# A change to a kernel

A Trainium2 kernel in Tile for eight cores. Each change is traced through the code before it is run; then its result is given, and at the end why.

## The inputs

From the reference program:

~~~python
D_MODEL = 2048
BATCH = 1
SEQ = 512
DEPTH = 1
MEM_LEN = 256
HEAD_DIM = 128
N_CONV_GROUPS = 4
CONV_W = N_CONV_GROUPS * HEAD_DIM
CONV_K = 31
N_FOX_HEADS = 8
FOX_W = N_FOX_HEADS * HEAD_DIM
N_MEM_HEADS = 4
MEM_W = N_MEM_HEADS * HEAD_DIM
MIX_W = CONV_W + FOX_W + MEM_W
Q_BLOCK = 128
EPS = 1e-6
FORGET_BIAS_INIT = 2.0
SPLITS = (
    CONV_W,
    2 * CONV_W,
    3 * CONV_W,
    3 * CONV_W + FOX_W,
    3 * CONV_W + 2 * FOX_W,
    3 * CONV_W + 3 * FOX_W,
    3 * CONV_W + 3 * FOX_W + N_FOX_HEADS,
    3 * CONV_W + 4 * FOX_W + N_FOX_HEADS,
    3 * CONV_W + 4 * FOX_W + N_FOX_HEADS + MEM_W,
)
D_IN = 3 * CONV_W + 4 * FOX_W + N_FOX_HEADS + 2 * MEM_W
kernel_name = "hybrid_conformer_fox_memory_layer"
_drawn_inputs = setup_float32
def setup_float32(seed: int = 0) -> dict:
    key = jax.random.key(0)
    ks = jax.random.split(key, 16)
    n = jax.random.normal
    f32 = jnp.float32
    return {
        "x": n(ks[0], (BATCH, SEQ, D_MODEL), f32),
        "mem": n(ks[1], (BATCH, MEM_LEN, D_MODEL), f32),
        "norm_g": 1.0 + 0.05 * n(ks[2], (DEPTH, D_MODEL), f32),
        "mem_norm_g": 1.0 + 0.05 * n(ks[3], (DEPTH, D_MODEL), f32),
        "w_in": n(ks[4], (DEPTH, D_MODEL, D_IN), f32) * D_MODEL ** -0.5,
        "b_f": FORGET_BIAS_INIT + 0.1 * n(ks[5], (DEPTH, N_FOX_HEADS), f32),
        "conv_w": n(ks[6], (DEPTH, CONV_K, CONV_W), f32) * CONV_K ** -0.5,
        "conv_b": 0.02 * n(ks[7], (DEPTH, CONV_W), f32),
        "conv_ln_g": 1.0 + 0.05 * n(ks[8], (DEPTH, CONV_W), f32),
        "conv_ln_b": 0.02 * n(ks[9], (DEPTH, CONV_W), f32),
        "w_conv_pw": n(ks[10], (DEPTH, CONV_W, CONV_W), f32) * CONV_W ** -0.5,
        "w_mem_kv": n(ks[11], (DEPTH, D_MODEL, 2 * MEM_W), f32) * D_MODEL ** -0.5,
        "w_out": n(ks[12], (DEPTH, MIX_W, D_MODEL), f32) * MIX_W ** -0.5,
        "final_g": 1.0 + 0.05 * n(ks[13], (D_MODEL,), f32),
    }
def setup_float32(seed=0):
    import zlib
    import numpy as np
    out = dict(_drawn_inputs(seed))
    spreads = {}
    factors = {'norm_g': 2.746,
     'mem_norm_g': 8.0,
     'b_f': 52.72,
     'conv_b': 7.977,
     'conv_ln_g': 5.575,
     'conv_ln_b': 36.416}
    for name, (base, spread) in spreads.items():
        noise = np.random.default_rng([zlib.crc32(name.encode()), seed]).standard_normal(out[name].shape)
        drawn = base * np.exp(spread * noise) if base else spread * noise
        out[name] = __import__('jax').numpy.asarray(drawn.astype(out[name].dtype))
    for name, factor in factors.items():
        out[name] = (out[name] * factor).astype(out[name].dtype)
    return out
def setup_inputs():
    return {k: jnp.asarray(v).astype(jnp.bfloat16) for k, v in setup_float32(0).items()}
~~~

## The kernel

This version passes the check below.

~~~python
from concourse import mybir
import concourse.bass as bass
from concourse.libnrt import PhysicalAddress, get_dma_mask_from_physical, logical_to_physical_core_id
BF = mybir.dt.bfloat16
F32 = mybir.dt.float32
I32 = mybir.dt.int32
ALU = mybir.AluOpType
ACTF = mybir.ActivationFunctionType
AX = mybir.AxisListType
ET = mybir.EngineType
EPS = 1e-6
AXES = ("core_a", "core_b", "hbm")
GROUPS = [list(range(8))]
D = 2048
FAR = 1e30
QSCALE = 128.0 ** -0.5
def input_shard_spec():
    return {
        "x": (None, None, AXES),
        "mem": (None, None, AXES),
        "norm_g": (None, AXES),
        "mem_norm_g": (None, AXES),
        "conv_w": (None, None, AXES),
        "conv_b": (None, AXES),
        "w_mem_kv": (None, None, AXES),
        "w_out": (None, None, AXES),
        "final_g": (AXES,),
    }
def kernel(tc, ins, outs):
    nc = tc.nc
    out = outs[0]
    V, A, P, T, SP = nc.vector, nc.scalar, nc.gpsimd, nc.tensor, nc.sync
    SYNC = mybir.DependencyInfo(mybir.DependencyClass.Sync, mybir.DependencyReason.DATA)
    with (
        tc.sbuf_pool(name="sb", bufs=1) as sb,
        tc.sbuf_pool(name="wk", bufs=2) as wk,
        tc.psum_pool(name="pp", bufs=2) as pp,
        tc.psum_pool(name="pm", bufs=4) as pm,
        tc.psum_pool(name="pz", bufs=1) as pz,
        tc.manual_schedule(engines={ET.PE, ET.DVE, ET.Activation, ET.Pool}),
    ):
        def st(shape, dt, name):
            return sb.tile(shape, dt, name=name, tag=name)
        def pmt(shape, dt, name):
            return pm.tile(shape, dt, name=name, tag="pm")
        xT = [st([128, 8, 512], BF, f"xT{i}") for i in range(2)]
        s_all = st([128, 8, 4], F32, "s_all")
        s_mem = st([128, 8, 2], F32, "s_mem")
        memT = [st([128, 8, 256], BF, f"memT{i}") for i in range(2)]
        u_all = st([128, 4, 64], BF, "u_all")
        cg_all = st([128, 4, 64], BF, "cg_all")
        f_all = st([128, 8, 2], BF, "f_all")
        kv_all = st([128, 8, 256], BF, "kv_all")
        mq_all = st([128, 8, 64], BF, "mq_all")
        yf_all = [st([128, 8, 128], BF, f"yf_all{i}") for i in range(4)]
        yc_all = st([128, 4, 8, 64], BF, "yc_all")
        ym_all = st([128, 4, 8, 64], BF, "ym_all")
        z_all = [st([128, 8, 256], BF, f"z_all{b}") for b in range(4)]
        zq = [st([128, 8, 4], BF, f"zq{b}") for b in range(4)]
        shared = [*xT, *xT, s_all, f_all, s_mem, *memT, u_all, cg_all, kv_all, mq_all, *yf_all, yc_all, ym_all, *z_all, *zq]
        xr = st([128, 4, 256], BF, "xr")
        gg = st([128, 4], BF, "gg")
        for i in range(2):
            SP.dma_start(out=xr[:, 2 * i:2 * i + 2, :], in_=ins["x"][0, i * 256:(i + 1) * 256, :].rearrange("(b p) c -> p b c", p=128))
            if i == 0:
                SP.dma_start(out=gg[:, 0:2], in_=ins["norm_g"][0, :].rearrange("(k p) -> p k", p=128))
        mr = st([128, 2, 256], BF, "mr")
        pida = A.partition_id()
        pid = SP.partition_id()
        w_in = ins["w_in"]
        late, late2, late3, late4 = [], [], [], []
        def wslice(dst, col, n):
            return SP.dma_start(out=dst, in_=w_in[0, :, bass.ds(col, n)].rearrange("(j p) c -> p j c", p=128))
        def whalf(eng, dst, col, n, kk):
            return eng.dma_start(out=dst[:, kk::2, :], in_=w_in[0, :, bass.ds(col, n)].rearrange("(r k p) c -> k p r c", k=2, p=128)[kk])
        def wt(n, name):
            return st([128, 16, n], BF, name)
        w_ab, w_q, w_k, w_v = wt(128, "w_ab"), wt(128, "w_q"), wt(128, "w_k"), wt(130, "w_v")
        w_cg, w_kv, w_mq, w_fg = wt(64, "w_cg"), wt(128, "w_kv"), wt(128, "w_mq"), wt(128, "w_fg")
        w_o = wt(256, "w_o")
        w_pw = st([128, 4, 512], BF, "w_pw")
        cw = st([128, 64], BF, "cw")
        gf = st([128, 256], BF, "gf")
        bf_t = st([128, 1], BF, "bf_t")
        cb_t = st([64, 1], BF, "cb_t")
        lng = st([128, 8], BF, "lng")
        V.memset(cw[:], 0.0)
        fc = st([128, 2, 8], BF, "fc")
        whalf(A, w_ab[:, :, 0:64], pida * 64, 64, 0)
        whalf(A, w_ab[:, :, 64:128], pida * 64 + 512, 64, 0)
        first = [whalf(SP, w_q[:], pid * 128 + 1536, 128, 0)]
        first.append(SP.dma_start(out=fc[:], in_=w_in[0, bass.ds(pid * 256, 256), 4608:4616].rearrange("(k p) c -> p k c", p=128)))
        second = [whalf(SP, w_k[:], pid * 128 + 2560, 128, 0),
                  whalf(SP, w_v[:, :, 0:128], pid * 128 + 3584, 128, 0)]
        third = [whalf(SP, w_ab[:, :, 0:64], pid * 64, 64, 1),
                 whalf(SP, w_ab[:, :, 64:128], pid * 64 + 512, 64, 1),
                 SP.dma_start(out=cw[0:31, :], in_=ins["conv_w"][0, :, :]),
                 whalf(SP, w_q[:], pid * 128 + 1536, 128, 1)]
        late.append(whalf(SP, w_k[:], pid * 128 + 2560, 128, 1))
        late.append(SP.dma_start(out=gg[:, 2:4], in_=ins["mem_norm_g"][0, :].rearrange("(k p) -> p k", p=128)))
        late.append(SP.dma_start(out=mr[:], in_=ins["mem"][0, :, :].rearrange("(b p) c -> p b c", p=128)))
        late.append(whalf(SP, w_v[:, :, 0:128], pid * 128 + 3584, 128, 1))
        late.append(SP.dma_start(out=cb_t[:], in_=ins["conv_b"][0, :].rearrange("(c o) -> c o", o=1)))
        late.append(wslice(w_cg[:], pid * 64 + 1024, 64))
        late.append(SP.dma_start(out=bf_t[:], in_=ins["b_f"][0:1, bass.ds(pid, 1)].to_broadcast([128, 1])))
        late.append(SP.dma_start(out=lng[:, 0:4], in_=ins["conv_ln_g"][0, :].rearrange("(p c) -> p c", c=4)))
        late.append(SP.dma_start(out=lng[:, 4:8], in_=ins["conv_ln_b"][0, :].rearrange("(p c) -> p c", c=4)))
        for kk, group in enumerate((late, late2)):
            group.append(SP.dma_start(out=w_kv[:, kk::2, :], in_=ins["w_mem_kv"][0, :, :].rearrange("(r k p) c -> k p r c", k=2, p=128)[kk]))
        late2.append(whalf(SP, w_mq[:], pid * 128 + 5640, 128, 0))
        late2.append(whalf(SP, w_mq[:], pid * 128 + 5640, 128, 1))
        late2.append(wslice(w_fg[:], pid * 128 + 4616, 128))
        late3.append(SP.dma_start(out=w_pw[:], in_=ins["w_conv_pw"][0, :, :].rearrange("(p c) o -> p c o", c=4)))
        late4.append(SP.dma_start(out=w_o[:, 0:4, :], in_=ins["w_out"][0, 0:512, :].rearrange("(p r) c -> p r c", r=4)))
        for i, n in ((4, 4), (8, 8)):
            late4.append(SP.dma_start(out=w_o[:, i:i + n, :], in_=ins["w_out"][0, i * 128:(i + n) * 128, :].rearrange("(j p) c -> p j c", p=128)))
        late4.append(SP.dma_start(out=gf[:], in_=ins["final_g"][:].rearrange("(o c) -> o c", o=1).to_broadcast([128, 256])))
        def after(group, ev, why):
            for i in group:
                tc.add_manual_dep(i.ins, ev.ins.name, SYNC, reason=why)
        ident = st([128, 128], BF, "ident")
        P.memset(ident[:], 0.0)
        P.affine_select(out=ident[:], in_=ident[:], pattern=[[-1, 128]], compare_op=ALU.not_equal,
                        fill=1.0, base=0, channel_multiplier=1)
        cmask = st([128, 128], BF, "cmask")
        P.memset(cmask[:], 0.0)
        P.affine_select(out=cmask[:], in_=cmask[:], pattern=[[-1, 128]], compare_op=ALU.is_ge,
                        fill=FAR, base=0, channel_multiplier=1)
        onesf = st([128, 128], F32, "onesf")
        V.memset(onesf[:], 1.0)
        ones_m = st([128, 128], BF, "ones_m")
        V.memset(ones_m[:], 1.0)
        U4 = [st([128, 544], BF, f"U4{g}") for g in range(2)]
        V.memset(U4[0][:], 0.0)
        warm = st([128, 1], F32, "warm")
        A.activation(warm[:], onesf[:, 0:1], ACTF.Sqrt)
        gT = st([128, 4], F32, "gT")
        V.tensor_copy(gT[:, 0:2], gg[:, 0:2])
        with tc.collective(replica_groups=GROUPS, shared_outs=[t[:] for t in shared], sems=len(shared) - 5) as cc:
            sems = list(cc.sems)
            def together(*sends):
                sem = sems.pop(0)
                inc = sum(cc.remote_dma_broadcast_einops(dst, src, remote_sem=sem, **kw) for dst, src, kw in sends)
                cc.wait_inc(sem, inc, acquire=[dst for dst, _, _ in sends])
            def bcast(dst, src, **kw):
                together((dst, src, kw))
            ALL = dict(repeat="R p f -> S p R f")
            BLK = dict(repeat="R p c f -> S p c R f")
            ROWS = dict(rearrange="R (a b) (S f) -> S (R a) b f", sizes={"a": 16, "b": 4, "f": 64})
            ssq = st([128, 6], F32, "ssq")
            sqj = st([128, 256], BF, "sqj")
            xg = [st([128, 512], BF, f"xg{kk}") for kk in range(2)]
            ps_t = {(kk, h): pmt([128, 2, 128], BF, f"ps_t{kk}{h}") for kk in range(2) for h in range(2)}
            xev = []
            def xput(kk, h):
                xev.append(V.tensor_scalar(xg[kk][:, h * 256:(h + 1) * 256], ps_t[kk, h][:].rearrange("p b f -> p (b f)"),
                                gT[:, kk:kk + 1], None, ALU.mult))
                more = [(s_all[:].bitcast(I32), ssq[:, 0:4].bitcast(I32), ALL)] if (kk, h) == (0, 1) else []
                together(*more, (xT[kk][:, :, h * 256:(h + 1) * 256], xg[kk][:, h * 256:(h + 1) * 256], ALL))
            def xtr(kk, h):
                for b in (2 * h, 2 * h + 1):
                    T.transpose(ps_t[kk, h][:, b - 2 * h, :], xr[:, b, kk * 128:(kk + 1) * 128], ident[:])
            ps_wm = pz.tile([128, 512], F32, name="ps_wm", tag="pz1")
            def pe_warm(n):
                for i in range(n):
                    T.matmul(ps_wm[:], lhsT=ones_m[:], rhs=U4[0][:, 0:512], start=True, stop=True)
            pe_warm(3)
            xtr(0, 0)
            xtr(0, 1)
            pe_warm(7)
            for b in range(2):
                A.activation(sqj[:], xr[:, b, :], ACTF.Square, accum_out=ssq[:, b:b + 1])
            xput(0, 0)
            after(first, xev[-1], "x goes first")
            sqk = st([128, 256], BF, "sqk")
            for b in range(2, 4):
                V.tensor_tensor_reduce(out=sqk[:], in0=xr[:, b, :], in1=xr[:, b, :], scale=1.0, scalar=0.0,
                                       op0=ALU.mult, op1=ALU.add, accum_out=ssq[:, b:b + 1])
            V.memset(U4[1][:], 0.0)
            xput(0, 1)
            after(second, xev[-1], "x goes first")
            ones32 = st([1, 512], F32, "ones32")
            V.memset(ones32[:], 1.0)
            id32 = st([128, 128], F32, "id32")
            V.tensor_copy(id32[:], ident[:])
            e4 = st([128, 32], BF, "e4")
            for t in range(4):
                V.tensor_copy(e4[32 * t:32 * t + 32, :], ident[32 * t:32 * t + 32, 32 * t:32 * t + 32])
            def mm(ps, w, src, lo, hi):
                for i in range(lo, hi):
                    kk, r = i // 8, i % 8
                    T.matmul(ps, lhsT=w[:, 2 * r + kk, :], rhs=src[kk][:, r, :], start=(i == 0), stop=(i == 15))
            def proj(w, name, lo=0, hi=16, ps=None):
                if ps is None:
                    ps = pp.tile([128, 512], F32, name=name, tag="pp")
                mm(ps[:], w, xT, lo, hi)
                return ps
            ps_ab = [pz.tile([128, 256], F32, name=f"ps_ab{h}", tag=f"pz{h}") for h in range(2)]
            def abmm(kk, h):
                for r in range(8):
                    T.matmul(ps_ab[h][:], lhsT=w_ab[:, 2 * r + kk, :], rhs=xT[kk][:, r, h * 256:(h + 1) * 256],
                             start=(kk == 0 and r == 0), stop=(kk == 1 and r == 7))
            ps_q = [pp.tile([128, 256], F32, name=f"ps_q{h}", tag="pp") for h in range(2)]
            def qmm(kk, h):
                for r in range(8):
                    T.matmul(ps_q[h][:], lhsT=w_q[:, 2 * r + kk, :], rhs=xT[kk][:, r, h * 256:(h + 1) * 256],
                             start=(kk == 0 and r == 0), stop=(kk == 1 and r == 7))
            ps_v = [pmt([128, 2, 129], F32, f"ps_v{hb}") for hb in range(2)]
            ps_R = pmt([128, 512], F32, "ps_R")
            ps_k = pmt([128, 512], F32, "ps_k")
            def vproj(b, kk):
                for r in range(8):
                    T.matmul(ps_v[b // 2][:, b % 2, :], lhsT=xT[kk][:, r, b * 128:(b + 1) * 128],
                             rhs=w_v[:, 2 * r + kk, 0:129], start=False, stop=(kk == 1 and b % 2 == 1 and r == 7))
            abmm(0, 0)
            xtr(1, 0)
            xtr(1, 1)
            for ps in ps_v:
                T.matmul(ps[:].rearrange("p b f -> p (b f)"), lhsT=ones_m[:], rhs=U4[0][:, 0:258], start=True, stop=False)
            qmm(0, 0)
            abmm(0, 1)
            qmm(0, 1)
            fs = st([128, 8, 2], BF, "fs")
            A.activation(fs[:], fc[:].rearrange("p k c -> p c k"), ACTF.Copy)
            bcast(f_all[:].rearrange("p r k -> p (r k)").bitcast(I32).rearrange("p (r f) -> p r f", r=8), fs[:].rearrange("p c k -> p (c k)").bitcast(I32),
                  rearrange="R p (S f) -> S p R f", sizes={"f": 1})
            A.activation(w_v[:, :, 128], f_all[:].rearrange("p r k -> p (r k)"), ACTF.Copy)
            xput(1, 0)
            after(third, xev[-1], "x goes first")
            rc = st([128, 4], F32, "rc")
            V.reduce_sum(rc[:, 0:4], s_all[:].rearrange("p r f -> p f r"), axis=AX.X)
            V.tensor_scalar(rc[:, 0:4], rc[:, 0:4], 1.0 / D, EPS, ALU.mult, ALU.add)
            A.activation(rc[:, 0:4], rc[:, 0:4], ACTF.Sqrt)
            A.activation(warm[:], onesf[:, 0:1], ACTF.Tanh)
            V.reciprocal(rc[:, 0:4], rc[:, 0:4])
            dg = st([128, 2, 4, 128], BF, "dg")
            rcb = st([128, 4], BF, "rcb")
            rcl = st([128, 4], F32, "rcl")
            V.tensor_copy(rcb[:], rc[:])
            V.tensor_tensor(out=rcl[:], in0=rc[:], in1=rcb[:], op=ALU.subtract)
            for i, part in enumerate((rcb, rcl)):
                V.tensor_tensor(out=dg[:, i], in0=ident[:].unsqueeze(1).to_broadcast([128, 4, 128]),
                                in1=part[:].unsqueeze(2).to_broadcast([128, 4, 128]), op=ALU.mult)
            rch = st([128, 4], F32, "rch")
            V.tensor_scalar(rch[:], rc[:], 0.5, None, ALU.mult)
            xput(1, 1)
            after(late, xev[-1], "x goes first")
            for b in range(4):
                P.memset(z_all[b][:, 1:8, :].bitcast(I32), 0)
                P.memset(zq[b][:, 1:8, :].bitcast(I32), 0)
            cbc = st([128, 512], F32, "cbc")
            P.partition_broadcast(cbc[:, 0:8], onesf[0:1, 0:8])
            proj(w_k, "ps_k", 0, 8, ps_k)
            pidt = T.partition_id()
            below = "a core index is below 8, so its quarter is 0 or 1"
            half, flip = [nc.s_assert_within(v >> 2, 0, 1, skip_runtime_bounds_check_because=below) for v in (pidt, 7 - pidt)]
            for b in range(4):
                vproj(b, 0)
            for i in range(2):
                T.matmul(ps_R[:], lhsT=ones_m[:], rhs=dg[:, i].rearrange("p b f -> p (b f)"), start=(i == 0), stop=(i == 1))
            R = st([128, 512], F32, "R")
            A.activation(R[:], ps_R[:], ACTF.Copy)
            idkv = st([128, 384], BF, "idkv")
            V.tensor_copy(idkv[:, 0:128], ident[:])
            cw4 = st([128, 2, 4, 32], BF, "cw4")
            V.tensor_copy(cw4[:], cw[:].rearrange("k (g c) -> k g c", g=2).unsqueeze(2).to_broadcast([128, 2, 4, 32]))
            abmm(1, 0)
            qmm(1, 0)
            abmm(1, 1)
            ps_cw = pz.tile([128, 2, 32], F32, name="ps_cw", tag="pz0")
            for g in range(2):
                T.matmul(ps_cw[:, g, :], lhsT=cw4[:, g, :, :].rearrange("k t c -> k (t c)"), rhs=ident[:, 0:32], start=True, stop=True)
            qmm(1, 1)
            ab = wk.tile([128, 512], F32, name="ab", tag="g")
            th = wk.tile([64, 512], F32, name="th", tag="t")
            u = st([64, 512], BF, "u")
            def gate_a(h):
                sl = slice(h * 256, (h + 1) * 256)
                V.tensor_tensor(out=ab[64:128, sl], in0=ps_ab[h][64:128, :], in1=R[64:128, sl], op=ALU.mult)
                A.activation(th[:, sl], ab[64:128, sl], ACTF.Tanh, scale=0.5)
                V.tensor_tensor(out=ab[0:64, sl], in0=ps_ab[h][0:64, :], in1=R[0:64, sl], op=ALU.mult)
            def gate_b(h):
                sl = slice(h * 256, (h + 1) * 256)
                V.scalar_tensor_tensor(out=u[:, sl], in0=th[:, sl], scalar=1.0, in1=ab[0:64, sl], op0=ALU.add, op1=ALU.mult)
                for g in range(2):
                    for t in range(4):
                        dst, src = U4[g][32 * t:32 * t + 32, h * 256 + 30 - t:h * 256 + 286 - t], u[32 * g:32 * g + 32, sl]
                        if 4 * g + t < 5:
                            V.tensor_copy(dst, src)
                        else:
                            A.activation(dst, src, ACTF.Copy)
            gate_a(0)
            gate_b(0)
            gate_a(1)
            cwT = st([128, 2, 8], F32, "cwT")
            for t in range(4):
                V.tensor_copy(cwT[32 * t:32 * t + 32, :, :], ps_cw[32 * t:32 * t + 32, :, t::4])
            taps = st([128, 16, 32], BF, "taps")
            V.tensor_tensor(out=taps[:], in0=e4[:].unsqueeze(1).to_broadcast([128, 16, 32]),
                            in1=cwT[:].rearrange("p g j -> p (g j)").unsqueeze(2).to_broadcast([128, 16, 32]), op=ALU.mult)
            gate_b(1)
            ps_mt = pz.tile([128, 2, 256], BF, name="ps_mt", tag="pz1")
            proj(w_k, "ps_k", 8, 16, ps_k)
            for kk in range(2):
                for b in range(2):
                    T.transpose(ps_mt[:, kk, b * 128:(b + 1) * 128], mr[:, b, kk * 128:(kk + 1) * 128], ident[:])
            V.tensor_copy(gT[:, 2:4], gg[:, 2:4])
            mg = [st([128, 256], BF, f"mg{kk}") for kk in range(2)]
            for kk in range(2):
                V.tensor_scalar(mg[kk][:], ps_mt[:, kk, :], gT[:, 2 + kk:3 + kk], None, ALU.mult)
            for b in range(2):
                A.activation(sqj[:], mr[:, b, :], ACTF.Square, accum_out=ssq[:, 4 + b:5 + b])
            ps_c = pz.tile([128, 256], F32, name="ps_c", tag="pz0")
            for jj in range(8):
                for h in range(2):
                    for g in range(2):
                        T.matmul(ps_c[h * 64 + g * 32:h * 64 + g * 32 + 32, :], lhsT=taps[:, g * 8 + jj, :],
                                 rhs=U4[g][:, 4 * jj + h * 256:4 * jj + h * 256 + 256], start=(jj == 0), stop=(jj == 7))
            cb32 = st([64, 1], F32, "cb32")
            V.tensor_copy(cb32[:], cb_t[:])
            u_c = st([64, 512], BF, "u_c")
            for h in range(2):
                ev = V.tensor_scalar(u_c[:, h * 256:(h + 1) * 256], ps_c[h * 64:(h + 1) * 64, :], 0.5, cb32[:, 0:1], ALU.mult, ALU.add)
            msem = sems.pop(0)
            whole = dict(remote_sem=msem, repeat="R p f -> S p R f")
            inc = cc.remote_dma_broadcast_einops(s_mem[:].bitcast(I32), ssq[:, 4:6].bitcast(I32), **whole)
            inc += cc.remote_dma_broadcast_einops(memT[0][:], mg[0][:], **whole)
            bcast(u_all[:], u_c[:], **ROWS)
            inc += cc.remote_dma_broadcast_einops(memT[1][:], mg[1][:], **whole)
            cc.wait_inc(msem, inc, acquire=[s_mem[:], memT[0][:], memT[1][:]])
            after(late2, ev, "u goes first")
            qT = st([128, 512], BF, "qT")
            for h in range(2):
                sl = slice(h * 256, (h + 1) * 256)
                V.scalar_tensor_tensor(out=qT[:, sl], in0=ps_q[h][:], scalar=-QSCALE, in1=R[:, sl], op0=ALU.mult, op1=ALU.mult)
            kT = st([128, 512], BF, "kT")
            V.tensor_tensor(out=kT[:], in0=ps_k[:], in1=R[:], op=ALU.mult)
            v_sb = st([128, 4, 128], BF, "v_sb")
            fz = st([128, 4], F32, "fz")
            bf32 = st([128, 1], F32, "bf32")
            V.tensor_copy(bf32[:], bf_t[:])
            ln32 = st([128, 8], F32, "ln32")
            V.tensor_copy(ln32[:], lng[:])
            vproj(0, 1)
            vproj(1, 1)
            for b in range(2):
                A.activation(v_sb[:, b, :], ps_v[0][:, b, 0:128], ACTF.Copy, scale=rch[:, b:b + 1])
            V.tensor_tensor(out=fz[:, 0:2], in0=ps_v[0][:, :, 128], in1=rc[:, 0:2], op=ALU.mult)
            vproj(2, 1)
            vproj(3, 1)
            ps_m = pmt([128, 128], F32, "ps_m")
            for c in range(4):
                T.matmul(ps_m[:, 0:64], lhsT=ones_m[:], rhs=u_all[:, c, :], start=(c == 0), stop=(c == 3))
            ud = st([128, 4, 64], F32, "ud")
            mu = st([128, 64], F32, "mu")
            usq = st([128, 4, 64], BF, "usq")
            V.tensor_tensor(out=fz[:, 2:4], in0=ps_v[1][:, :, 128], in1=rc[:, 2:4], op=ALU.mult)
            V.tensor_scalar(fz[:], fz[:], bf32[:, 0:1], None, ALU.add)
            na = st([128, 4], F32, "na")
            V.scalar_tensor_tensor(out=na[:], in0=fz[:], scalar=-1.0, in1=fz[:], op0=ALU.mult, op1=ALU.min)
            V.tensor_scalar(mu[:], ps_m[:, 0:64], -1.0 / 512, None, ALU.mult)
            V.tensor_tensor(out=ud[:], in0=u_all[:], in1=mu[:].unsqueeze(1).to_broadcast([128, 4, 64]), op=ALU.add)
            V.tensor_tensor(out=usq[:], in0=ud[:], in1=ud[:], op=ALU.mult)
            rm = st([128, 2], F32, "rm")
            V.reduce_sum(rm[:], s_mem[:].rearrange("p r f -> p f r"), axis=AX.X)
            V.tensor_scalar(rm[:], rm[:], 1.0 / D, EPS, ALU.mult, ALU.add)
            ee = st([128, 4], F32, "ee")
            A.activation(ee[:], na[:], ACTF.Exp)
            ln = st([128, 4], F32, "ln")
            A.activation(ln[:], ee[:], ACTF.Ln, bias=1.0)
            A.activation(rm[:], rm[:], ACTF.Ln)
            for b in range(2, 4):
                A.activation(v_sb[:, b, :], ps_v[1][:, b - 2, 0:128], ACTF.Copy, scale=rch[:, b:b + 1])
            lf = st([128, 4], F32, "lf")
            lpb = st([1, 512], F32, "lpb")
            lrow = st([1, 512], F32, "lrow")
            V.scalar_tensor_tensor(out=lf[:], in0=fz[:], scalar=0.0, in1=ln[:], op0=ALU.min, op1=ALU.subtract)
            A.dma_start(out=lpb[0:1, :].rearrange("o (p b) -> o p b", b=4), in_=lf[:, 0:4])
            ps_cg = pp.tile([128, 256], F32, name="ps_cg", tag="pp")
            for i in range(16):
                kk, r = i // 8, i % 8
                for h in range(2):
                    T.matmul(ps_cg[h * 64:(h + 1) * 64, :], lhsT=w_cg[:, 2 * r + kk, :], rhs=xT[kk][:, r, h * 256:(h + 1) * 256],
                             start=(i == 0), stop=(i == 15))
            for c in range(4):
                T.matmul(ps_m[:, 64:128], lhsT=ones_m[:], rhs=usq[:, c, :], start=(c == 0), stop=(c == 3))
            rv = st([128, 64], F32, "rv")
            V.tensor_scalar(rv[:], ps_m[:, 64:128], 1.0 / 512, EPS, ALU.mult, ALU.add)
            A.activation(rv[:], rv[:], ACTF.Ln)
            A.activation(rm[:], rm[:], ACTF.Exp, scale=-0.5)
            rpb = st([1, 256], F32, "rpb")
            A.dma_start(out=rpb[0:1, :].rearrange("o (p b) -> o p b", b=2), in_=rm[:, 0:2])
            A.activation(rv[:], rv[:], ACTF.Exp, scale=-0.5)
            A.activation(lrow[:].rearrange("o (b p) -> o b p", b=4), lpb[:].rearrange("o (p b) -> o b p", b=4), ACTF.Copy)
            cg = st([64, 512], BF, "cg")
            for h in range(2):
                V.tensor_tensor(out=cg[:, h * 256:(h + 1) * 256], in0=ps_cg[h * 64:(h + 1) * 64, :],
                                in1=R[h * 64:(h + 1) * 64, h * 256:(h + 1) * 256], op=ALU.mult)
            csem = sems.pop(0)
            inc = cc.remote_dma_broadcast_einops(cg_all[:], cg[:], remote_sem=csem, **ROWS)
            PT = st([128, 4, 512], BF, "PT")
            nm = st([128, 4], F32, "nm")
            rl = st([128, 4], F32, "rl")
            pes = [None] * 4
            pss = [None] * 4
            def scores(qb):
                n = (qb + 1) * 128
                ps_s = pmt([128, 512], F32, f"ps_s{qb}")
                T.matmul(ps_s[:, 0:n], lhsT=qT[:, qb * 128:n], rhs=kT[:, 0:n], start=True, stop=False)
                T.matmul(ps_s[:, qb * 128:n], lhsT=ident[:], rhs=cmask[:], start=False, stop=True)
                pss[qb] = ps_s
            def soft(qb):
                n = (qb + 1) * 128
                ps_s = pss[qb]
                s_sb = wk.tile([128, 512], F32, name="s_sb", tag="s_sb", bufs=4)
                V.tensor_tensor_reduce(out=s_sb[:, 0:n], in0=cbc[:, 0:n], in1=ps_s[:, 0:n], scale=1.0, scalar=3.0e38,
                                       op0=ALU.add, op1=ALU.min, accum_out=nm[:, qb:qb + 1])
                pe = wk.tile([128, 512], BF, name="pe", tag="pe", bufs=4)
                A.activation(pe[:, 0:n], s_sb[:, 0:n], ACTF.Exp, scale=-1.0, bias=nm[:, qb:qb + 1], accum_out=rl[:, qb:qb + 1])
                pes[qb] = pe
            def normp(qb):
                n = (qb + 1) * 128
                if qb % 2 == 0:
                    V.reciprocal(rl[:, qb:qb + 2], rl[:, qb:qb + 2])
                if qb < 2:
                    V.tensor_scalar(pes[qb][:, 0:n], pes[qb][:, 0:n], rl[:, qb:qb + 1], None, ALU.mult)
                else:
                    A.activation(pes[qb][:, 0:n], pes[qb][:, 0:n], ACTF.Copy, scale=rl[:, qb:qb + 1])
            pps = [None] * 4
            def probsT(qb):
                ps_p = pmt([128, 4, 128], BF, f"ps_p{qb}")
                for kb in range(qb + 1):
                    T.transpose(ps_p[:, kb, :], pes[qb][:, kb * 128:(kb + 1) * 128], ident[:])
                pps[qb] = ps_p
            def putP(qb):
                V.tensor_copy(PT[:, 0:qb + 1, qb * 128:(qb + 1) * 128], pps[qb][:, 0:qb + 1, :])
            def rgate(src, name):
                t = st([128, 4, 64], F32, "t" + name)
                A.activation(t[:], src, ACTF.Tanh, scale=0.5)
                s_ = st([128, 4, 64], F32, "s" + name)
                V.scalar_tensor_tensor(out=s_[:], in0=t[:], scalar=1.0, in1=src, op0=ALU.add, op1=ALU.mult)
                return s_
            ps_kv = pp.tile([128, 256], F32, name="ps_kv", tag="pp")
            mm(ps_kv[:], w_kv, memT, 0, 16)
            crow = st([1, 512], F32, "crow")
            V.tensor_tensor_scan(out=crow[:], data0=ones32[:], data1=lrow[:], initial=0.0, op0=ALU.mult, op1=ALU.add)
            P.partition_broadcast(cbc[:], crow[:])
            Rm = st([128, 256], F32, "Rm")
            P.partition_broadcast(Rm[:], rpb[:])
            scores(0)
            scores(1)
            ps_mq = proj(w_mq, "ps_mq", 0, 2)
            V.tensor_tensor(out=idkv[:, 128:384].rearrange("q (b p) -> q b p", b=2), in0=ps_kv[:].rearrange("q (b p) -> q b p", b=2),
                            in1=Rm[:].rearrange("q (p b) -> q b p", b=2), op=ALU.mult)
            soft(0)
            soft(1)
            proj(w_mq, "ps_mq", 2, 9, ps_mq)
            kv = st([128, 256], BF, "kv")
            ps_kt = pmt([128, 2, 128], F32, "ps_kt")
            for mb in range(2):
                T.matmul(ps_kt[:, mb, :], lhsT=idkv[:, bass.ds(half * (128 * (mb + 1)), 128)],
                         rhs=idkv[:, bass.ds(flip * (128 * (mb + 1)), 128)], start=True, stop=True)
            ev = A.activation(kv[:], ps_kt[:].rearrange("p b f -> p (b f)"), ACTF.Copy)
            inc += cc.remote_dma_broadcast_einops(kv_all[:], kv[:], remote_sem=csem, **ALL)
            cc.wait_inc(csem, inc, acquire=[cg_all[:], kv_all[:]])
            after(late3, ev, "keys go first")
            V.tensor_tensor(out=ud[:], in0=ud[:], in1=rv[:].unsqueeze(1).to_broadcast([128, 4, 64]), op=ALU.mult)
            V.tensor_tensor(out=ud[:], in0=ud[:], in1=ln32[:, 0:4].unsqueeze(2).to_broadcast([128, 4, 64]), op=ALU.mult)
            V.tensor_tensor(out=ud[:], in0=ud[:], in1=ln32[:, 4:8].unsqueeze(2).to_broadcast([128, 4, 64]), op=ALU.add)
            ut = st([128, 4, 64], F32, "ut")
            A.activation(ut[:], ud[:], ACTF.Tanh, scale=0.5)
            us = st([128, 4, 64], BF, "us")
            V.scalar_tensor_tensor(out=us[:], in0=ut[:], scalar=1.0, in1=ud[:], op0=ALU.add, op1=ALU.mult)
            normp(0)
            normp(1)
            proj(w_mq, "ps_mq", 9, 16, ps_mq)
            mq = st([128, 512], BF, "mq")
            ev = V.tensor_tensor(out=mq[:], in0=ps_mq[:], in1=R[:], op=ALU.mult)
            after(late4, ev, "queries go first")
            bcast(mq_all[:], mq[:], rearrange="R p (S f) -> S p R f", sizes={"f": 64})
            scores(2)
            scores(3)
            tgc = st([128, 4, 64], F32, "tgc")
            A.activation(tgc[:], cg_all[:], ACTF.Tanh, scale=0.5)
            soft(2)
            soft(3)
            sgc = st([128, 4, 64], F32, "sgc")
            V.scalar_tensor_tensor(out=sgc[:], in0=tgc[:], scalar=1.0, in1=cg_all[:], op0=ALU.add, op1=ALU.mult)
            normp(2)
            normp(3)
            ps_w = pz.tile([128, 4, 64], F32, name="ps_w", tag="pz1")
            def pconv():
                for co in range(4):
                    for ci in range(4):
                        T.matmul(ps_w[:, co, :], lhsT=w_pw[:, ci, co::4], rhs=us[:, ci, :], start=(ci == 0), stop=(ci == 3))
            def yconv():
                y_c = st([128, 4, 64], BF, "y_c")
                V.scalar_tensor_tensor(out=y_c[:], in0=ps_w[:], scalar=0.25, in1=sgc[:], op0=ALU.mult, op1=ALU.mult)
                bcast(yc_all[:], y_c[:], repeat="R p c f -> S p c R f")
            ps_fg = [pp.tile([128, 256], F32, name=f"ps_fg{h}", tag="pp") for h in range(2)]
            fg = wk.tile([128, 512], F32, name="fg", tag="g")
            ft = wk.tile([128, 512], F32, name="ft", tag="t")
            fo = st([128, 512], F32, "fo")
            y_f = st([128, 512], BF, "y_f")
            def fgmm(h, lo, hi):
                for i in range(lo, hi):
                    kk, r = i // 8, i % 8
                    T.matmul(ps_fg[h][:], lhsT=w_fg[:, 2 * r + kk, :], rhs=xT[kk][:, r, h * 256:(h + 1) * 256],
                             start=(i == 0), stop=(i == 15))
            def fgate(h):
                sl = slice(h * 256, (h + 1) * 256)
                V.tensor_tensor(out=fg[:, sl], in0=ps_fg[h][:], in1=R[:, sl], op=ALU.mult)
                A.activation(ft[:, sl], fg[:, sl], ACTF.Tanh, scale=0.5)
            fgmm(0, 0, 14)
            nm2 = st([128, 2], F32, "nm2")
            rl2 = st([128, 2], F32, "rl2")
            pe2 = st([128, 2, 256], BF, "pe2")
            PTm = st([128, 2, 2, 128], BF, "PTm")
            ps_ms = pmt([128, 2, 256], F32, "ps_ms")
            for h in range(4):
                t = h % 2
                T.matmul(ps_ms[t * 64:(t + 1) * 64, h // 2, :], lhsT=mq_all[:, h, :], rhs=kv_all[:, h, :], start=True, stop=True)
            V.reduce_max(nm2[:], ps_ms[:], axis=AX.X)
            V.tensor_scalar(nm2[:], nm2[:], -QSCALE, None, ALU.mult)
            for i in range(2):
                A.activation(pe2[:, i, :], ps_ms[:, i, :], ACTF.Exp, scale=QSCALE, bias=nm2[:, i:i + 1], accum_out=rl2[:, i:i + 1])
            fgmm(0, 14, 16)
            probsT(0)
            probsT(1)
            putP(0)
            putP(1)
            pconv()
            fgate(0)
            yconv()
            V.reciprocal(rl2[:], rl2[:])
            for i in range(2):
                V.tensor_scalar(pe2[:, i, :], pe2[:, i, :], rl2[:, i:i + 1], 0.5, ALU.mult, ALU.mult)
            fgmm(1, 0, 6)
            probsT(2)
            probsT(3)
            ps_o = [pp.tile([128, 256], F32, name="ps_o0", tag="pp"), pmt([128, 256], F32, "ps_o1")]
            def values(qb):
                for kb in range(qb + 1):
                    T.matmul(ps_o[qb // 2][:, (qb % 2) * 128:(qb % 2) * 128 + 128], lhsT=v_sb[:, kb, :],
                             rhs=PT[:, kb, qb * 128:(qb + 1) * 128], start=(kb == 0), stop=(kb == qb))
            def fox_o(h):
                sl = slice(h * 256, (h + 1) * 256)
                V.tensor_tensor(out=fo[:, sl], in0=fg[:, sl], in1=ps_o[h][:], op=ALU.mult)
            def fox_y(qb):
                sl = slice(qb * 128, (qb + 1) * 128)
                V.scalar_tensor_tensor(out=y_f[:, sl], in0=ft[:, sl], scalar=1.0, in1=fo[:, sl], op0=ALU.add, op1=ALU.mult)
                return yf_all[qb][:], y_f[:, sl], ALL
            values(0)
            values(1)
            fgmm(1, 6, 8)
            ps_mp = pmt([128, 2, 2, 128], BF, "ps_mp")
            for i in range(2):
                for mb in range(2):
                    T.transpose(ps_mp[:, mb, i, :], pe2[:, i, mb * 128:(mb + 1) * 128], ident[:])
            A.activation(PTm[:], ps_mp[:], ACTF.Copy)
            fox_o(0)
            together(fox_y(0))
            yf1 = fox_y(1)
            inc = cc.remote_dma_broadcast_einops(yf1[0], yf1[1], remote_sem=sems[0], **ALL)
            putP(2)
            putP(3)
            fgmm(1, 8, 13)
            def split(pool, tags, b):
                return [(pool.tile([128, hi - lo], F32, name=f"ps_z{b}{lo}", tag=t), lo, hi) for t, lo, hi in zip(tags, (0, 192), (192, 256))]
            ps_z = [split(pz, ("pz0", "pz1"), 0)]
            def zres(b):
                for part in ps_z[b]:
                    T.matmul(part[0][:], lhsT=ident[:], rhs=xr[:, b, part[1]:part[2]], start=True, stop=False)
            zres(0)
            ps_om = pmt([128, 4, 64], F32, "ps_om")
            for h in range(4):
                for mb in range(2):
                    T.matmul(ps_om[:, h, :], lhsT=kv_all[:, 4 + h, mb * 128:(mb + 1) * 128],
                             rhs=PTm[:, mb, h // 2, (h % 2) * 64:(h % 2) * 64 + 64], start=(mb == 0), stop=(mb == 1))
            sgm = rgate(mq_all[:, 4:8, :], "gm")
            y_m = st([128, 4, 64], BF, "y_m")
            V.tensor_tensor(out=y_m[:], in0=ps_om[:], in1=sgm[:], op=ALU.mult)
            inc += cc.remote_dma_broadcast_einops(ym_all[:], y_m[:], remote_sem=sems[0], **BLK)
            cc.wait_inc(sems.pop(0), inc, acquire=[yf1[0], ym_all[:]])
            fgmm(1, 13, 16)
            values(2)
            values(3)
            fgate(1)
            fox_o(1)
            together(fox_y(2), fox_y(3))
            A.activation(warm[:], onesf[:, 0:1], ACTF.Sqrt)
            ps_z.append(split(pp, ("pp", "pp"), 1))
            ps_z.append(split(pm, ("pm", "pm"), 2))
            ps_z.append(split(pm, ("pm", "pm"), 3))
            def zrow(b, part, src, base, last=False):
                ps, lo, hi = part
                for c in range(4):
                    T.matmul(ps[:], lhsT=src[:, c, 2 * b:2 * b + 2, :].rearrange("p r f -> p (r f)"),
                             rhs=w_o[:, base + c, lo:hi], start=False, stop=(last and c == 3))
            def zconv(b):
                if b:
                    zres(b)
                for part in ps_z[b]:
                    zrow(b, part, yc_all, 0)
            def zfox(b, part):
                ps, lo, hi = part
                for r in range(8):
                    T.matmul(ps[:], lhsT=yf_all[b][:, r, :], rhs=w_o[:, 4 + r, lo:hi], start=False, stop=False)
            def zsquare(b, i):
                ps, lo, hi = ps_z[b][i]
                zj = wk.tile([128, 256], BF, name="zj", tag="zj")
                A.activation(zj[:, lo:hi], ps[:], ACTF.Square, accum_out=zq[b][:, 0, 2 * i:2 * i + 2].bitcast(F32))
            def zgain(b, i):
                ps, lo, hi = ps_z[b][i]
                V.tensor_tensor(out=z_all[b][:, 0, lo:hi], in0=ps[:], in1=gf[:, lo:hi], op=ALU.mult)
            zsem = [[sems.pop(0) for _ in range(2)] for _ in range(4)]
            zloc = sems.pop(0)
            epst = st([128, 1], F32, "epst")
            V.memset(epst[:], EPS)
            def zmm(b):
                if b == 0:
                    for part in ps_z[b]:
                        zfox(b, part)
                    zconv(1)
                    zconv(2)
                for i, part in enumerate(ps_z[b]):
                    if b:
                        zfox(b, part)
                    zrow(b, part, ym_all, 12, last=True)
            def zsend(b):
                for arm in tc.SwitchCoreId([ET.Pool], n=256):
                    rank = arm.logical % 8
                    base = arm.logical - rank
                    phys = [logical_to_physical_core_id(base + r, arm.node_id_4 & 1, trn_type="TRN2") for r in range(8)]
                    masks = [get_dma_mask_from_physical(p, phys[0]) for p in phys]
                    to = PhysicalAddress.from_phys(phys[0])
                    values = [z_all[b][:]] if b == 0 else [z_all[b][:, :, 0:192], z_all[b][:, :, 192:256]]
                    pieces = [(zq[b][:], zsem[b][0])] + [(v, zsem[b][-1]) for v in values]
                    if rank == 0:
                        for sem in zsem[b]:
                            mine = [ap for ap, sm in pieces if sm is sem]
                            cc.wait_inc(sem, len(mine) * sum(m.bit_count() for m in masks[1:]), acquire=mine)
                    else:
                        for ap, sem in pieces:
                            cc.remote_dma(ap[:, rank, :].bitcast(I32), ap[:, 0, :].bitcast(I32), remote_sem=sem,
                                          pid=to.pnc, routing_id=to.rid, dma_engine_mask=masks[rank], local_sem=zloc)
                        if b == 3:
                            cc.wait_inc(zloc, 11 * masks[rank].bit_count(),
                                        acquire_for_writing=[t[:, 0, :] for t in (*z_all, *zq)], block_collective=True)
            obs, sds = [], []
            def total(b):
                s1 = wk.tile([128, 1], F32, name="s1", tag="s1", bufs=4)
                V.reduce_sum(s1[:], zq[b][:].bitcast(F32), axis=AX.XY)
                sds.append(s1)
            def root(b):
                A.activation(sds[b][:], sds[b][:], ACTF.Sqrt, scale=1.0 / D, bias=epst[:])
            def recip(b):
                V.reciprocal(sds[b][:], sds[b][:])
                obs.append(wk.tile([128, 8, 256], BF, name="ob", tag="ob", bufs=4))
            def final(b, lo, hi):
                V.tensor_scalar(obs[b][:, lo:hi, :], z_all[b][:, lo:hi, :], sds[b][:, 0:1], None, ALU.mult)
            zconv(0)
            zmm(0)
            zsquare(0, 0)
            zgain(0, 1)
            zgain(0, 0)
            zsquare(0, 1)
            zsend(0)
            zmm(1)
            zsquare(1, 0)
            zgain(1, 0)
            zsquare(1, 1)
            zgain(1, 1)
            zsend(1)
            zmm(2)
            total(0)
            root(0)
            recip(0)
            zsquare(2, 0)
            zsquare(2, 1)
            final(0, 0, 4)
            zgain(2, 0)
            zgain(2, 1)
            zsend(2)
            zconv(3)
            total(1)
            root(1)
            final(0, 4, 8)
            recip(1)
            final(1, 0, 8)
            total(2)
            zmm(3)
            zsquare(3, 0)
            zsquare(3, 1)
            root(2)
            zgain(3, 0)
            zgain(3, 1)
            zsend(3)
            recip(2)
            final(2, 0, 8)
            total(3)
            root(3)
            recip(3)
            final(3, 0, 2)
            final(3, 2, 8)
            with tc.If(pid == 0):
                for b, lo, hi in ((0, 0, 4), (0, 4, 8), (1, 0, 8), (2, 0, 8), (3, 0, 2), (3, 2, 8)):
                    SP.dma_start(out=out[0, b * 128:(b + 1) * 128, lo * 256:hi * 256], in_=obs[b][:, lo:hi, :].rearrange("p r c -> p (r c)"))
~~~

## The check

Each version is built for the chip and then run in the instruction-level simulator with its race detector on. The run must end, and the outputs must be finite and agree with the reference within bounds. A version can fail by a data race, a semaphore race, a deadlock, NaN or inf, wrong values, a read of memory that it has not written, or a refusal by the build. The simulator fills memory that was never written with NaN and refuses most reads of bytes that still belong to an earlier tile. Tile gives a tile its slot at its first write; tiles of one tag take their slots in the order in which the code first writes them, while other ready work may be reordered; a deadlock over slots is found when the kernel is built.

## Change 1, to the kernel above

~~~diff
--- before.py
+++ after.py
@@ -68,7 +68,7 @@
         pida = A.partition_id()
         pid = SP.partition_id()
         w_in = ins["w_in"]
-        late, late2, late3, late4 = [], [], [], []
+        late, late2, late2b, late2c, late4 = [], [], [], [], []
         def wslice(dst, col, n):
             return SP.dma_start(out=dst, in_=w_in[0, :, bass.ds(col, n)].rearrange("(j p) c -> p j c", p=128))
         def whalf(eng, dst, col, n, kk):
@@ -108,9 +108,9 @@
         for kk, group in enumerate((late, late2)):
             group.append(SP.dma_start(out=w_kv[:, kk::2, :], in_=ins["w_mem_kv"][0, :, :].rearrange("(r k p) c -> k p r c", k=2, p=128)[kk]))
         late2.append(whalf(SP, w_mq[:], pid * 128 + 5640, 128, 0))
-        late2.append(whalf(SP, w_mq[:], pid * 128 + 5640, 128, 1))
-        late2.append(wslice(w_fg[:], pid * 128 + 4616, 128))
-        late3.append(SP.dma_start(out=w_pw[:], in_=ins["w_conv_pw"][0, :, :].rearrange("(p c) o -> p c o", c=4)))
+        late2b.append(whalf(SP, w_mq[:], pid * 128 + 5640, 128, 1))
+        late2c.append(wslice(w_fg[:], pid * 128 + 4616, 128))
+        late4.append(SP.dma_start(out=w_pw[:], in_=ins["w_conv_pw"][0, :, :].rearrange("(p c) o -> p c o", c=4)))
         late4.append(SP.dma_start(out=w_o[:, 0:4, :], in_=ins["w_out"][0, 0:512, :].rearrange("(p r) c -> p r c", r=4)))
         for i, n in ((4, 4), (8, 8)):
             late4.append(SP.dma_start(out=w_o[:, i:i + n, :], in_=ins["w_out"][0, i * 128:(i + n) * 128, :].rearrange("(j p) c -> p j c", p=128)))
@@ -374,8 +374,9 @@
             lf = st([128, 4], F32, "lf")
             lpb = st([1, 512], F32, "lpb")
             lrow = st([1, 512], F32, "lrow")
-            V.scalar_tensor_tensor(out=lf[:], in0=fz[:], scalar=0.0, in1=ln[:], op0=ALU.min, op1=ALU.subtract)
+            ev = V.scalar_tensor_tensor(out=lf[:], in0=fz[:], scalar=0.0, in1=ln[:], op0=ALU.min, op1=ALU.subtract)
             A.dma_start(out=lpb[0:1, :].rearrange("o (p b) -> o p b", b=4), in_=lf[:, 0:4])
+            after(late2b, ev, "gates go first")
             ps_cg = pp.tile([128, 256], F32, name="ps_cg", tag="pp")
             for i in range(16):
                 kk, r = i // 8, i % 8
@@ -387,9 +388,10 @@
             rv = st([128, 64], F32, "rv")
             V.tensor_scalar(rv[:], ps_m[:, 64:128], 1.0 / 512, EPS, ALU.mult, ALU.add)
             A.activation(rv[:], rv[:], ACTF.Ln)
-            A.activation(rm[:], rm[:], ACTF.Exp, scale=-0.5)
+            ev = A.activation(rm[:], rm[:], ACTF.Exp, scale=-0.5)
             rpb = st([1, 256], F32, "rpb")
             A.dma_start(out=rpb[0:1, :].rearrange("o (p b) -> o p b", b=2), in_=rm[:, 0:2])
+            after(late2c, ev, "row scales go first")
             A.activation(rv[:], rv[:], ACTF.Exp, scale=-0.5)
             A.activation(lrow[:].rearrange("o (b p) -> o b p", b=4), lpb[:].rearrange("o (p b) -> o b p", b=4), ACTF.Copy)
             cg = st([64, 512], BF, "cg")
@@ -454,7 +456,7 @@
                             in1=Rm[:].rearrange("q (p b) -> q b p", b=2), op=ALU.mult)
             soft(0)
             soft(1)
-            proj(w_mq, "ps_mq", 2, 9, ps_mq)
+            proj(w_mq, "ps_mq", 2, 12, ps_mq)
             kv = st([128, 256], BF, "kv")
             ps_kt = pmt([128, 2, 128], F32, "ps_kt")
             for mb in range(2):
@@ -463,7 +465,6 @@
             ev = A.activation(kv[:], ps_kt[:].rearrange("p b f -> p (b f)"), ACTF.Copy)
             inc += cc.remote_dma_broadcast_einops(kv_all[:], kv[:], remote_sem=csem, **ALL)
             cc.wait_inc(csem, inc, acquire=[cg_all[:], kv_all[:]])
-            after(late3, ev, "keys go first")
             V.tensor_tensor(out=ud[:], in0=ud[:], in1=rv[:].unsqueeze(1).to_broadcast([128, 4, 64]), op=ALU.mult)
             V.tensor_tensor(out=ud[:], in0=ud[:], in1=ln32[:, 0:4].unsqueeze(2).to_broadcast([128, 4, 64]), op=ALU.mult)
             V.tensor_tensor(out=ud[:], in0=ud[:], in1=ln32[:, 4:8].unsqueeze(2).to_broadcast([128, 4, 64]), op=ALU.add)
@@ -473,7 +474,7 @@
             V.scalar_tensor_tensor(out=us[:], in0=ut[:], scalar=1.0, in1=ud[:], op0=ALU.add, op1=ALU.mult)
             normp(0)
             normp(1)
-            proj(w_mq, "ps_mq", 9, 16, ps_mq)
+            proj(w_mq, "ps_mq", 12, 16, ps_mq)
             mq = st([128, 512], BF, "mq")
             ev = V.tensor_tensor(out=mq[:], in0=ps_mq[:], in1=R[:], op=ALU.mult)
             after(late4, ev, "queries go first")
@@ -529,13 +530,13 @@
             probsT(1)
             putP(0)
             putP(1)
-            pconv()
             fgate(0)
-            yconv()
             V.reciprocal(rl2[:], rl2[:])
             for i in range(2):
                 V.tensor_scalar(pe2[:, i, :], pe2[:, i, :], rl2[:, i:i + 1], 0.5, ALU.mult, ALU.mult)
             fgmm(1, 0, 6)
+            pconv()
+            yconv()
             probsT(2)
             probsT(3)
             ps_o = [pp.tile([128, 256], F32, name="ps_o0", tag="pp"), pmt([128, 256], F32, "ps_o1")]
~~~

### Trace

1. The hunks, in order.
   - Hunk 1 replaces list `late3` with `late2b` and `late2c`.
   - Hunk 2 moves the odd half of `w_mq` into `late2b`, `w_fg` into `late2c` and `w_pw` into `late4`. Destinations and sources keep their shapes.
   - Hunk 3 names the `lf` instruction `ev` and gates `late2b` on it.
   - Hunk 4 names the in-place Exp on `rm` `ev` and gates `late2c` on it.
   - Hunk 5 widens the `ps_mq` accumulation chunk from 2..9 to 2..12.
   - Hunk 6 drops `after(late3, ev, "keys go first")`.
   - Hunk 7 shrinks the last chunk to 12..16.
   - Hunk 8 moves `pconv()` and `yconv()` after `fgmm(1, 0, 6)`. This touches `ps_w` (tag pz1), `y_c`, `yc_all` and one popped semaphore.

2. Names. Does any use of `late3` remain? It had three places: the list line, the `w_pw` append and the `after`. All three are replaced or removed. `late2b` and `late2c` are filled before their `after` calls. Every weight load still belongs to exactly one list, and each of `late`, `late2`, `late2b`, `late2c`, `late4` meets one `after`. No name is left undefined.

3. The value of `ev`. `after(late2, ev, "u goes first")` runs before hunk 3, so it still holds the `u_c` instruction. `after(late2b, ...)` takes `lf`, and `after(late2c, ...)` takes the `rm` Exp. The kv activation assigns `ev` with no reader. Then `ev = V.tensor_tensor(out=mq[:]...)` precedes `after(late4, ...)`. Each list gets the intended event, and plain Vector and Scalar instructions already serve as such events elsewhere (`mq`, `kv`).

4. Can the gate on `late2b` close a cycle? `lf` reads `fz` and `ln`. `fz` comes from `ps_v`, `rc` and `bf32`, and `ln` from `ee` and `na`. The loads behind these are `w_v` and `bf_t`, both in `second` or `late`, which are gated on `xput` events. In front of `lf` on Vector stand `mu` (from `ps_m`, needing `u_all`) and `rm` (from `s_mem`). Those need `mr`, `cw`, `cb_t`, `gg[:, 2:4]`, `w_ab`, `w_k` and `w_q`, all in earlier groups. Nothing behind `lf` needs `w_mq` or `w_kv`. On TensorE the first `w_mq` reader is `proj(w_mq, "ps_mq", 0, 2)`, after the `ps_cg` chain, the second `ps_m` group, `ps_kv` and `scores(1)`. All the matmuls `lf` needs are earlier on that queue, so even if a reader of the even half had to wait for both halves the chain would go forward only.

5. Can the gate on `late2c` close a cycle? On Scalar the Exp on `rm` stands behind `A.activation(rv[:], rv[:], ACTF.Ln)`, which needs `ps_m[:, 64:128]`, which TensorE writes after the `ps_cg` matmuls. These read `w_cg`, in `late`, and `xT`. The slot of `ps_cg` under tag pp was freed by the `qT` reads of `ps_q`. None of this uses `w_fg`; its first reader is `fgmm(0, 0, 14)`, far later.

6. The SP queue. A blocked DMA there can hold up what follows it. The traced order is `late`, `late2` (w_kv odd, w_mq even), `late2b`, `late2c`, then `late4` with `w_pw` first and `w_o`, `gf` behind. The gates occur in the order `xput(1, 1)`, `u_c`, `lf`, `rm` Exp, `mq`. Does a gate need a load queued behind it? `mq` needs both `w_mq` halves, `w_kv` by queue order on TensorE, and `R`; it needs neither `w_pw`, `w_o` nor `gf`. The gates therefore open in queue order. The small loads into `lpb` and `rpb` are issued from `A`, and each stands behind its own producer. The Trainium skill's DMA page says transfers from different issuing engines interleave on the same 16 engines and are ordered only by completion semaphores; the readers of `lrow` and `Rm` rely on tracked dependencies, not on queue order.

7. The `ps_mq` chunks. They are now 0..2, 2..12, 12..16: first trip i=0 has kk=0, r=0, `start=True`; a middle trip i=11 has kk=1, r=3, weight column 2·3+1=7; the last i=15 has kk=1, r=7, column 15, `stop=True`. Sixteen indices are covered once. Between chunks TensorE writes `ps_kt`, a different live tile and so a different bank. By the Trainium skill's PSUM page a `first_mm` clears bits only in its own bank and quadrants, so the partial sum survives. Indices 8..11 now stand in front of the `ps_kt` matmuls and so of the kv broadcast; they need only `xT` and the odd half, whose gate is `lf`. No core's kv send depends on another core's receipt of kv.

8. `w_pw` in time. It now loads after `mq`. Its only readers are in `pconv`, which TensorE reaches after `ps_mq`'s last matmul, `scores(2)`, `scores(3)`, `ps_ms`, both `probsT` and `fgmm(1, 0, 6)`. `mq` is on Vector and needs no load of `late4`, so the load starts and `pconv` waits for its completion. The reader is traced after the load, hence the wait is a tracked read-after-write.

9. Tag pz1 after the move. First writes run `ps_wm`, `ps_ab1`, `ps_mt`, `ps_w`, then the 192..256 part of `ps_z` block 0. `pconv` is still ahead of `zres(0)`, so that order holds with one buffer. `ps_mt` was last read by `mg`. `zres(0)` waits for `yconv`'s read; on Vector `yconv` stands after the `pe2` scalings and in front of `fox_o(0)`. It needs `pconv` and `sgc`, both earlier.

10. Could Vector and TensorE block each other there? TensorE before `pconv`: `fgmm(1, 0, 6)` takes a pp slot, the one `ps_mq` held, released by `mq`. `fgate(0)` is on Vector ahead of `yconv` and needs `fgmm(0, ...)`, already past. After `pconv`, `probsT(2)` and `probsT(3)` take pm slots of `ps_s3` and `ps_ms`, released by `soft(3)` and by the reduce and Exp on `ps_ms`, all ahead of `yconv`. `ps_o0` takes `ps_fg0`'s slot, released by `fgate(0)`. `ps_mp` and `ps_om` follow `putP(0)` and `putP(1)`, and `ps_o1` follows `putP(2)`, behind `fox_o(0)`, whose `values` matmuls precede it. No edge points backward.

11. `ps_w` numbers. Four groups of four matmuls into one bank, co=0..3, columns 64·co, each group finished before the next `start`. A later `start` clears bits, not data, so finished columns stay. `fgmm(1)` rests at index 6 in its own bank meanwhile.

12. Semaphores. `yconv` still pops after the `mq_all` broadcast and before `together(fox_y(0))`, since no pop lies between its old and new place. The counts and the order of the broadcasts are the same on all cores, and `yc_all` is read first in `zconv`, later than the wait.

13. Weighing. No fault survived. The riskiest access is the read of `w_pw` in `pconv` now that the load is gated on `mq`; it closes by `ev = V.tensor_tensor(out=mq[:]...)` depending only on loads queued ahead of `late4`. The forecast is a pass, with a small residue for how the builder schedules the regated SP loads, which the printed lines do not show.

Verdict before the run: it passes the check (chance of passing: 93 in 100).

### Result

The version passed the check.

## Why change 1 passed

A near version read memory that it had not written, or went out of bounds:

~~~text
concourse.bass_interp.WorkerFailure: Worker process crashed during simulation: 1 (exit code 1), 2 (exit code 1), 4 (exit code 1), 5 (exit code 1), 6 (exit code 1), 7 (exit code 1), 8 (exit code 1)
Worker 1 raised RuntimeError: Attempt to read data for psum tensor ps_w_750 (id: 26) accessed memory that's potentially conflicting with
- ps_mt_462 (line 302, id: 15)
(The other workers' errors are in this exception's `raised`, and on stderr.)
~~~

From that version to this one:

~~~diff
--- before.py
+++ after.py
@@ -532,5 +532,4 @@
             putP(1)
             fgate(0)
-            yconv()
             V.reciprocal(rl2[:], rl2[:])
             for i in range(2):
@@ -538,4 +537,5 @@
             fgmm(1, 0, 6)
             pconv()
+            yconv()
             probsT(2)
             probsT(3)
~~~

The easiest place to break was the moved pair. `yconv()` reads `ps_w` through `in0=ps_w[:]`, and only the sixteen matmuls in `pconv()` write it.

`ps_w` shares tag `pz1`, which has one buffer, and the tile before it there is `ps_mt`. The stated rule of the check is that a tile gets its slot at its first write. Until `pconv()` is traced, `ps_w` owns nothing and has no writer for a read to wait on.

The near version shows this. It left `yconv()` after `fgate(0)`, while `pconv()` came later, after `fgmm(1, 0, 6)`. Its Vector read therefore came before any matmul into `ps_w`, and the message names the pair: a read of `ps_w_750` conflicting with `ps_mt_462`.

This version traces `fgmm(1, 0, 6)`, `pconv()`, `yconv()`. The matmuls claim the slot after the `mg` reads of `ps_mt`, the Vector read depends on them, and `zres(0)` takes `pz1` only afterwards.

The other risk is `w_pw`, now gated on `mq`. `mq` needs nothing in `late4`, and `pconv()` is traced after that load. The simulator run settles nothing about the chip.

The trace in hindsight. The forecast was right. Step 9 decided it: it listed the `pz1` first writes as `ps_wm`, `ps_ab1`, `ps_mt`, `ps_w`, then block 0's 192..256 part, and noted that `yconv` "needs `pconv` and `sgc`, both earlier". That is the order the near version lacked. Step 13 named the `w_pw` read as riskiest instead; that access is also closed, by step 8.

The slot pairs in step 10, the sixteen indices in step 7 and the sixteen matmuls in step 11 recount correctly. Step 2 overstates one thing: the two even halves of `w_ab`, issued as `whalf(A, w_ab[:, :, 0:64], pida * 64, 64, 0)` and its neighbour, belong to no list, so not every weight load is in exactly one, and the "all in earlier groups" of step 4 is wrong for them too. Step 4 also leaves out `fc`, in `first`, which reaches `fz` through `f_all` and column 128 of `w_v`. Neither slip changes the forecast, because these loads wait for none of the new gates.

The run settles, for the simulator, the doubt left in step 13 about the regated SP loads: no deadlock was found. No step rested on left-out lines.

To carry over. When a change moves a helper that writes a PSUM tile later, check that each helper reading that tile stands behind it too, because in Tile, under a tag with one buffer, the earlier read finds the slot still belonging to the tag's previous tile.
